# A change to a kernel

A Trainium2 kernel in raw Bass. Each change is traced through the code before it is run; then its result is given, and at the end why.

## The inputs

From the reference program:

~~~python
D_MODEL = 1024
BATCH = 1
SEQ = 512
DEPTH = 2
N_A = DEPTH // 2
N_B = DEPTH - N_A
N_HEADS = 16
HEAD_DIM = D_MODEL // N_HEADS
D_FF = 4 * D_MODEL
CONV_W = 3
Q_BLOCK = 128
N_MOD = 6
EPS = 1e-6
kernel_name = "yoco_shortconv_fox_adaln_trunk"
_drawn_inputs = setup_inputs
def setup_inputs(seed: int = 0) -> dict:
    key = jax.random.key(seed)
    ks = jax.random.split(key, 24)
    D, H, hd, FF = D_MODEL, N_HEADS, HEAD_DIM, D_FF
    nrm = lambda k, shape, s: jax.random.normal(k, shape, jnp.float32) * s
    gain = lambda k, shape: 1.0 + 0.05 * jax.random.normal(k, shape, jnp.float32)
    return {
        "x": nrm(ks[0], (BATCH, SEQ, D), 1.0),
        "c": nrm(ks[1], (BATCH, D), 1.0),
        "ada_w": nrm(ks[2], (DEPTH, D, N_MOD * D), 0.5 * D ** -0.5),
        "ada_b": nrm(ks[3], (DEPTH, N_MOD * D), 0.1),
        "norm_mix_g": gain(ks[4], (DEPTH, D)),
        "norm_mlp_g": gain(ks[5], (DEPTH, D)),
        "sc_w_in": nrm(ks[6], (N_A, D, 3 * D), D ** -0.5),
        "sc_conv": nrm(ks[7], (N_A, CONV_W, D), CONV_W ** -0.5),
        "sc_w_out": nrm(ks[8], (N_A, D, D), D ** -0.5),
        "kv_norm_g": gain(ks[9], (D,)),
        "w_kv": nrm(ks[10], (D, 2 * D), D ** -0.5),
        "k_norm_g": gain(ks[11], (hd,)),
        "w_f": nrm(ks[12], (D, H), 0.5 * D ** -0.5),
        "b_f": jax.random.uniform(ks[13], (H,), jnp.float32, 1.0, 6.0),
        "q_w": nrm(ks[14], (N_B, D, D), D ** -0.5),
        "q_norm_g": gain(ks[15], (N_B, hd)),
        "o_w": nrm(ks[16], (N_B, D, D), D ** -0.5),
        "mlp_w1": nrm(ks[17], (DEPTH, D, FF), D ** -0.5),
        "mlp_w2": nrm(ks[18], (DEPTH, FF, D), FF ** -0.5),
    }
def setup_inputs(seed=0):
    import zlib
    import numpy as np
    out = dict(_drawn_inputs(seed))
    spreads = {}
    factors = {'kv_norm_g': 8.0, 'k_norm_g': 8.0, 'w_f': 8.0, 'q_norm_g': 8.0}
    for name, (base, spread) in spreads.items():
        noise = np.random.default_rng([zlib.crc32(name.encode()), seed]).standard_normal(out[name].shape)
        drawn = base * np.exp(spread * noise) if base else spread * noise
        out[name] = __import__('jax').numpy.asarray(drawn.astype(out[name].dtype))
    for name, factor in factors.items():
        out[name] = (out[name] * factor).astype(out[name].dtype)
    return out
~~~

## The kernel

This version passes the check below. Parts that the changes do not touch are left out, as marked.

~~~python
from contextlib import ExitStack
import concourse.bass as bass
from concourse import mybir
F32 = mybir.dt.float32
F32R = mybir.dt.float32r
BF16 = mybir.dt.bfloat16
ALU = mybir.AluOpType
ACT = mybir.ActivationFunctionType
AX_X = mybir.AxisListType.X
P = 128
D = 1024
T = 512
KT = D // P
TT = T // P
FF = 4 * D
CH = FF // D
HEADS = 16
HD = D // HEADS
# ... lines 19 to 41 left out
G_SLOT = {"a11": 0, "s1": 1, "a12": 2, "a22": 3}
SUM_SLOT = {"s2": 0, "s3": 1, "s4": 2}
REGION_AFTER_LAST = [0, 1, 4, 5, 2, 3, 6, 7]
LAST_BANKS = [7, 0]
GROUP = 4
# ... lines 47 to 52 stand in the diff
KVQ_ORDER = [("k", 0), ("v", 0), ("k", 1), ("q", 0), ("q", 1), ("v", 1)]
KVQ_ORDER += [(kind, j) for j in range(2, KT) for kind in "kqv"]
BLOCK_OF = {name: KVQ + n for n, name in enumerate(KVQ_ORDER)}
NORM_ORDER = [(kind, j) for j in range(KT) for kind in "kq"]
NORM_OF = {name: n for n, name in enumerate(NORM_ORDER)}
# ... lines 58 to 75 left out
def yoco_trunk(nc, x_in, c_in, ada_w, ada_b, norm_mix_g, norm_mlp_g, sc_w_in, sc_conv, sc_w_out,
# ... lines 77 to 80 left out
    def size(shape, dt):
        n = 2 if dt == BF16 else 4
        for s in shape[1:]:
            n *= s
        return -(-n // 64) * 64
# ... lines 86 to 93 left out
    def stacked(offset, specs):
        made = []
        for name, shape, dt in specs:
            made.append(at(name, shape, dt, offset))
            offset += size(shape, dt)
        return made
# ... lines 100 to 102 left out
    h_hi, h_lo = stacked(region_h, [("h_hi", act3, F32R), ("h_lo", act3, F32R)])
    region_g = region(2 * size(act3, F32))
    g_hi, g_lo = stacked(region_g, [("g_hi", act3, F32R), ("g_lo", act3, F32R)])
    ada_first, = stacked(region_g, [("ada_first", [P, ADA_SLOTS, KT, 2, P], F32)])
# ... lines 107 to 118 left out
    x_rows, = stacked(region_kv, [("x_rows", [P, TT, D], F32)])
# ... lines 120 to 128 left out
    x_rms_last, = stacked(region_kv + 2 * size([P, 2, 2, T], F32) + 2 * size([P, PT_BLOCKS, P], F32),
                          [("x_rms_last", [P, T], F32)])
    region_w = region(2 * size([P, GROUP, KT, P], F32))
    region_vp = region(size([P, TT, 4, HD], F32))
# ... lines 133 to 138 left out
    region_qk = region(2 * size([P, 2, T], F32))
    ta, ty = stacked(region_qk, [("ta", [P, 2, T], F32), ("ty", [P, 2, T], F32)])
    qk, = stacked(region_qk, [("qk", [P, 2, 2, T], F32R)])
    region_tb = region(size([P, 2, T], F32))
    tb, = stacked(region_tb, [("tb", [P, 2, T], F32)])
    first_sq_hi, = stacked(region_tb, [("first_sq_hi", [P, T], F32R)])
    sq_lo, = stacked(region_tb + size([P, T], F32), [("sq_lo", [P, T], F32R)])
    region_tc = region(size([P, 2, T], F32))
    tc, = stacked(region_tc, [("tc", [P, 2, T], F32)])
    sq_hi, = stacked(region_tc + size([P, T], F32), [("sq_hi", [P, T], F32R)])
    region_tv = region(size([P, T], F32))
# ... lines 150 to 156 left out
    assert top[0] == region_tv + size([P, 2, T], F32)
    ident = new("ident", [P, P], F32)
    ones = new("ones", [P, P], F32)
    v_parts, = stacked(region_vp, [("v_parts", [P, TT, 4, HD], F32R)])
    spare_lo, = stacked(region_vp, [("spare_lo", [P, 1, KT, P], F32R)])
    spare_raw, = stacked(region_vp, [("spare_raw", [P, 1, KT, P], F32)])
# ... lines 163 to 168 stand in the diff
    cols = new("cols", [P, ROWS], F32)
    ada_bias = new("ada_bias", [P, 2 * NMOD * KT], F32)
    mod = new("mod", [P, 2 * NMOD * KT], F32)
    gains = new("gains", [P, 4, KT], F32)
    c_act = new("c_act", [P, KT], F32)
# ... lines 174 to 186 left out
    g_places = [(region_tb, region_kv + 2 * size(w2_shape, F32)), (region_vp, region_qk)]
# ... lines 188 to 194 left out
    gs_lo, = stacked(region_g + size([P, 2, 2, 2, T], F32) + size([P, 2, T], F32), [("gs_lo", sum_shape, F32R)])
# ... lines 196 to 214 left out
    with ExitStack() as ctx:
        banks = ctx.enter_context(nc.psum_tensor("bank", [P, 8, T], F32))
        bank = [banks[:, i, :] for i in range(8)]
        def sem(name):
            return ctx.enter_context(nc.semaphore(name))
# ... lines 220 to 223 left out
        ada_in = [[sem(f"ada_in{s}{half}") for half in range(2)] for s in range(ADA_SLOTS)]
# ... lines 225 to 231 left out
        raw_in = [sem(f"raw_in{s}") for s in range(GROUP)]
# ... lines 233 to 236 left out
        act_step = sem("act_step")
        vec_step = sem("vec_step")
        cols_pe = sem("cols_pe")
        cols_ok = sem("cols_ok")
# ... lines 241 to 246 stand in the diff
        ada_used = sem("ada_used")
        ada_folded = sem("ada_folded")
        acc_zero = sem("acc_zero")
        ada_turned = sem("ada_turned")
        ada_red = sem("ada_red")
        mod_ok = sem("mod_ok")
        ms_ok = sem("ms_ok")
# ... lines 254 to 256 left out
        x_ok = sem("x_ok")
# ... lines 258 to 269 left out
        hi_ok = sem("hi_ok")
        lo_ok = sem("lo_ok")
        pe_done = sem("pe_done")
        bank_free = sem("bank_free")
# ... lines 274 to 334 left out
        HALF = [slice(0, T // 2), slice(T // 2, T)]
        HALF_OUT = [slice(0, T), slice(T, 2 * T)]
        ALL = slice(0, T)
        SPLIT = 3
# ... lines 339 to 349 left out
        OWN = [slice(0, HD), slice(HD, P)]
        @block.sync
        def _(sp):
            def columns(w, c0=0):
                v = w.rearrange("(k p) n -> p k n", p=P)
                return lambda i: (v[:, :, c0 + i * P:c0 + (i + 1) * P] if isinstance(i, int)
                                  else v[:, :, bass.ds(i * P + c0, P)])
            def load_block(s, block):
                sp.dma_start(raw[:, s, :, :], block).then_inc(raw_in[s], 16)
            c_g = columns(sc_w_in[0], D)
            for t in range(TT):
                sp.dma_start(x_rows[:, t, :], x_in[0, t * P:(t + 1) * P, :]).then_inc(x_loaded[t], 16)
            ada_rows = ada_w[0].rearrange("(k p) n -> p k n", p=P)
            def ada_unit(e):
                if e >= ADA_SLOTS:
                    sp.wait_ge(ada_strip, (e - ADA_SLOTS + 1) * STRIPS)
                for half in range(2):
                    k = slice(half * STRIPS, (half + 1) * STRIPS)
                    for n in range(2):
                        c0 = n * D + e * P
                        sp.dma_start(ada_first[:, e % ADA_SLOTS, k, n, :], ada_rows[:, k, c0:c0 + P]
                                     ).then_inc(ada_in[e % ADA_SLOTS][half], 16)
            first_w = sc_w_in[0].rearrange("(k p) n -> p k n", p=P)
            for k in range(KT):
                ada_unit(k)
                sp.dma_start(first_raw[:, k, :], first_w[:, k, D:D + GROUP * P]).then_inc(
# ... lines 376 to 390 left out
            def ada_pair(s, layer, part, pair):
                rows = bass.ds(pair * 2, 2) if not isinstance(pair, int) else slice(2 * pair, 2 * pair + 2)
                at = bass.ds(part * D, D) if not isinstance(part, int) else slice(part * D, (part + 1) * D)
                sp.dma_start(ada_raw[:, s, :].rearrange("p (a c) -> p a c", a=2),
                             ada_w[layer].rearrange("(k p) n -> p k n", p=P)[:, rows, at]).then_inc(ada_more[s], 16)
            def blocks(first, n, source, ada=None):
                with sp.Fori(0, n // GROUP) as i:
                    for s in range(GROUP):
                        sp.wait_ge(pe_done, 4 * i + (first + s) - 3)
                        load_block(s, source(4 * i + s))
                        if ada and s % 2:
                            layer, part = ada
                            sp.wait_ge(ada_used, 4 * i + (first + s - 1) - 2 + 2 * KT)
                            ada_pair(s // 2, layer, part, 2 * i + s // 2)
            def one_group(first, n0, source, slot_free, ada=None):
                for s in range(GROUP):
                    sp.wait_ge(*slot_free(s))
                    load_block(s, source(n0 + s))
                    if ada and s % 2:
                        layer, part = ada
                        sp.wait_ge(ada_used, first + n0 + s - 1 - 2 + 2 * KT)
# ... lines 412 to 429 left out
            first_slots = lambda s: (lo_ok, WOUT + 6) if s == 1 else (pe_done, MLP0 + s - 3)
            def last_mlp():
                up = columns(mlp_w1[1])
                w2 = mlp_w2[1].rearrange("(k p) n -> p k n", p=P)
                def load_up(n):
                    if n < UPS:
                        sp.wait_ge(pe_done, (MLP1 if n >= GROUP else OUT + GROUP) + n - 3)
                        load_block((MLP1 + n) % GROUP, up(n))
# ... lines 438 to 447 left out
                sp.wait_ge(pe_done, OUT + 1)
# ... lines 449 to 454 left out
                for c in range(LAST):
                    n0 = GROUP * (c + 2)
                    load_up(n0)
                    load_down("b11", c + 1, "p1")
                    load_up(n0 + 1)
                    load_down("b21", c + 1, "p2")
                    load_up(n0 + 2)
# ... lines 462 to 479 stand in the diff
                sp.wait_ge(pe_done, WOUT + GROUP + s - 3)
                block = columns(sc_w_out[0])(GROUP + s)
                if s == 1:
                    sp.dma_start(spare_raw[:, 0, :, :], block).then_inc(raw_in[s], 16)
                else:
                    load_block(s, block)
                if s % 2:
                    sp.wait_ge(ada_used, WOUT + GROUP + s - 1 - 2 + 2 * KT)
                    ada_pair(s // 2, 0, 5, 2 + s // 2)
# ... lines 489 to 518 left out
            for (kind, j), b in BLOCK_OF.items():
# ... lines 520 to 530 left out
                sp.wait_ge(pe_done, b - 3)
# ... lines 532 to 538 left out
            for n in range(KT):
# ... lines 540 to 545 left out
                if n < GROUP:
                    sp.wait_ge(pe_done, OUT + n - 3)
                    load_block(n, o_block(n))
                    continue
                if n == GROUP:
                    rest_of_pair(KT - 1)
                    sp.wait_ge(pe_done, BLOCK_OF["q", KT - 1] + 1)
# ... lines 553 to 567 left out
        def _(pool):
# ... lines 569 to 605 left out
            for half in range(2):
                other, one = OWN[1 - half], OWN[1 - half].start
# ... lines 608 to 614 left out
            pool.wait_ge(lo_ok, BLOCK_OF["q", 1] + 1)
# ... lines 616 to 622 left out
        def _(pe):
            mm, turn = nc.tensor.matmul, nc.tensor.transpose
# ... lines 625 to 628 left out
            def part_of(b, s, out, hi, lo, tiles, ready=None, cols=ALL, weights=(w_hi, w_lo)):
                pe.wait_ge(lo_ok, b + 1)
                for k in tiles:
                    if ready:
                        ready(k)
                    last = products(out, weights[0][:, s, k, :], weights[1][:, s, k, :], hi, lo, k, cols)
                return last
            def dense(g, jj, hi, lo, ready=None, between=None):
                if not isinstance(g, int) or g > 0:
                    pe.wait_ge(bank_free, 4 * g + jj - 3)
# ... lines 639 to 645 left out
                last.then_inc(pe_done, 1)
# ... lines 647 to 650 left out
            def norm_sum(n, half):
# ... lines 652 to 657 left out
                mm(out, ones[:], tb[:, 1 - half, cols], start=False, stop=True).then_inc(norm_pe, 1)
            def last_blocks(b, hi, lo, n, weights=(w_hi, w_lo)):
# ... lines 660 to 663 left out
                blocks = [b - SPLIT + 1 + i for i in range(SPLIT)]
                for one in blocks:
                    pe.wait_ge(bank_free, one - 3)
                    part(one, bank[one % GROUP], range(KT), HALF[0]).then_inc(half_done, 1)
                for one in blocks:
# ... lines 669 to 675 left out
                    last.then_inc(pe_done, 1)
            def first_blocks(base, targets, n, third):
                def step(which, half, k):
# ... lines 679 to 684 left out
                    last = products(out, weights_hi(k), weights_lo(k), h_hi, h_lo, k, HALF[half])
                    if half and k == KT - 1:
                        last.then_inc(done, 1)
                for half in range(2):
# ... lines 689 to 698 left out
                    if half == 0:
                        b, out = third
                        pe.wait_ge(half_ok, SPLIT * (n - 1) + 2)
                        part_of(b, b % GROUP, out, h_hi, h_lo, range(KT), cols=HALF[0])
            def block_target(b, out):
                return out, lambda k: w_hi[:, b % GROUP, k, :], lambda k: w_lo[:, b % GROUP, k, :], pe_done, (lo_ok, b + 1)
            def ada_sums(n):
                first, last = FOLD_PARTS[n]
                cols_out = slice(0, KT * (last - first))
                pe.wait_ge(ada_folded, FOLDS[n])
                pe.wait_ge(ada_red, n)
                for i in range(STRIPS):
                    strip = mm(bank[FOLD_BANK[n]][32 * i:32 * i + 32, cols_out], fold_sum[:],
# ... lines 712 to 723 stand in the diff
            nb = 2 * NMOD * KT
            turn(bank[6][:, 0:nb], rows_b[:], ident[0:nb, 0:nb]).then_inc(cols_pe, 1)
            def inv_turn():
                pe.wait_ge(inv_ok, 1)
                for t in range(TT):
# ... lines 729 to 734 stand in the diff
                    pe.wait_ge(ada_in[e % ADA_SLOTS][half], 32 * (e // ADA_SLOTS + 1))
# ... lines 736 to 742 stand in the diff
            def unit_sum(e):
                pe.wait_ge(ada_taken, e + 1)
                for n in range(2):
                    c = n * KT + e
                    one = mm(bank[6][:, n:n + 1], ada_acc[:, c * P:(c + 1) * P], ones[:, 0:1], start=(n == 0),
                             stop=True, skip_group_check=True)
                one.then_inc(ada_turned, 1)
            def x_turn(j):
                if j == 4:
                    pe.wait_ge(cols_ok, 1)
                if j > 5:
                    pe.wait_ge(x_ok, j - 1)
                for t in range(TT):
                    if j == 0:
                        pe.wait_ge(x_loaded[t], 16)
                    v = turn(bank[X_BANK[j]][:, t * P:(t + 1) * P], x_rows[:, t, j * P:(j + 1) * P], ident[:])
# ... lines 759 to 764 left out
            def first_products(k, blocks=range(FIRST_BLOCKS)):
                pe.wait_ge(lo_ok if k % 2 else first_lo_ok, k // 2 + 1)
                pe.wait_ge(hh_ok, H_MIX0 + k + 1)
                for b in blocks:
                    if k == 0:
                        pe.wait_ge(x_ok, b + 1 if b < GROUP else KT)
                    high, low = first_weights(b, k)
                    to = bank[FIRST_BANK[b]]
                    mm(to, high, h_hi[:, k, :], start=(k == 0), stop=False)
                    mm(to, low, h_hi[:, k, :], start=False, stop=False)
                    pe.wait_ge(h_ok, H_MIX0 + k + 1)
                    last = mm(to, high, h_lo[:, k, :], start=False, stop=(k == KT - 1))
                    if k == KT - 1:
                        last.then_inc(pe_done, 1)
                if b == FIRST_BLOCKS - 1 and k % 2 and k < KT - 1:
                    last.then_inc(first_used, 1)
            pe.wait_ge(cols_ok, 2)
            for j in range(4):
                x_turn(j)
            pe.wait_ge(c_ok, 2)
            unit_strips(0, (0,))
# ... lines 786 to 797 stand in the diff
            first_products(0, range(1, 2))
            unit_sum(1)
# ... lines 800 to 814 stand in the diff
                dense(WOUT // GROUP, jj, g_hi, g_lo, (lambda k: pe.wait_ge(g_ok, G_CONV + k + 1)) if jj == 0 else None)
            ada_sums(ADA_MLP)
            for jj in range(GROUP - SPLIT):
                dense(WOUT // GROUP + 1, jj, g_hi, g_lo)
            pe.wait_ge(ada_red, ADA_GATE2)
            last_blocks(WOUT + KT - 1, g_hi, g_lo, 1)
            def open_mlp(first, h_base, n):
                pe.wait_ge(bank_free, first - 3)
                first_blocks(h_base, [block_target(first + i, bank[i]) for i in range(2)], n, (first + 2, bank[2]))
                part_of(first + 2, 2, bank[2], h_hi, h_lo, range(KT), cols=HALF[1]).then_inc(pe_done, 1)
            def mlp(first, h_base, g_base, n):
                def up(c):
                    layer(first // GROUP + 4 * c, 2, h_hi, h_lo, None)
# ... lines 828 to 831 left out
                pe.wait_ge(bank_free, first)
                ada_sums(ADA_GATE2)
                for jj in range(3, 2 * GROUP):
                    dense(g + jj // GROUP, jj % GROUP, h_hi, h_lo)
# ... lines 836 to 839 left out
                layer(first // GROUP + 4 * (CH - 1), 1, h_hi, h_lo, None)
                ada_sums(ADA_ALL)
                layer(first // GROUP + 4 * (CH - 1) + 1, 1, h_hi, h_lo, None)
# ... lines 843 to 845 left out
            def up_block(n):
                b = MLP1 + n
                pe.wait_ge(bank_free, MLP1 if n < GROUP + 2 else b - 1)
                part_of(b, b % GROUP, bank[6 + n % 2], h_hi, h_lo, range(KT)).then_inc(pe_done, 1)
# ... lines 850 to 868 left out
            def gate_turn():
                pe.wait_ge(mod_ok, M_MLP1)
                pe.wait_ge(bank_free, MLP1)
# ... lines 872 to 876 left out
            def last_mlp():
# ... lines 878 to 893 left out
                def x_of_region(r, b=None, tiles=range(TT)):
# ... lines 895 to 900 left out
                    else:
                        pe.wait_ge(bank_free, MLP1 + UPS)
# ... lines 903 to 963 left out
            def logits(h):
# ... lines 965 to 967 left out
                for qt in Q_TILES:
                    at_bank, c0 = LOGITS_AT[qt]
                    c0 += qt * P
                    mm(bank[at_bank][:, c0:c0 + P], ident_b[:], mask_b[:], start=(qt > 0), stop=False,
                       skip_group_check=True)
# ... lines 973 to 975 left out
                for qt in Q_TILES:
# ... lines 977 to 981 left out
                    mm(o, queries[:, 1, half, q_cols], keys[:, 1, half, 0:n], start=False, stop=True,
                       skip_group_check=True).then_inc(s_ok, 1)
# ... lines 984 to 993 left out
            def output(h):
# ... lines 995 to 1003 left out
                def add(kt, t, start=False, stop=False):
# ... lines 1005 to 1122 left out
        def _(act):
# ... lines 1124 to 1129 left out
            def split(g, jj, beside=0):
                g, jj = g + jj // GROUP, jj % GROUP
                act.wait_ge(raw_in[jj], 16 * g + (16 - 16 * beside))
                go(w_hi[:, jj, :, :], raw[:, jj, :, :], ACT.Copy).then_inc(hi_ok, 1)
            def split_spare():
                act.wait_ge(raw_in[1], 16 * (WOUT // GROUP + 1) + 16)
                go(spare_hi[:, 0, :, :], spare_raw[:, 0, :, :], ACT.Copy).then_inc(hi_ok, 1)
            def split_out(s):
                act.wait_ge(out_raw_in[s], 16)
                go(out_hi[:, s, :, :], out_raw[:, s, :, :], ACT.Copy).then_inc(hi_ok, 1)
# ... lines 1140 to 1151 left out
            def norm_root(n, half, cols):
                act.wait_ge(norm_pe, norm_no(n, half))
                sums = bank[4][:, 0:cols.stop - cols.start]
                link(go(ty[:, 0, cols], sums, ACT.Ln, bias=eps_col[:], scale=1.0 / D))
                go(ty[:, 0, cols], ty[:, 0, cols], ACT.Exp, scale=-0.5).then_inc(norm_y, 1)
                go(tc[:, 0, cols], sums, ACT.Identity, bias=eps_col[:], scale=1.0 / D).then_inc(norm_v, 1)
            def h_tile(m, j, hi, shift, cols=ALL):
                act.wait_ge(hs_ok, m + 1)
                if shift is None:
                    go(hi[:, j, cols], hs_slot(j, cols), ACT.Copy).then_inc(hh_ok, 1)
                else:
                    go(hi[:, j, cols], hs_slot(j, cols), ACT.Identity, bias=shift).then_inc(hh_ok, 1)
            def kv_tile(m, j, cols):
                act.wait_ge(hs_ok, m + 1)
                go(h_hi[:, j, cols], rms_tile(j, cols), ACT.Copy, scale=kv_gain(j)).then_inc(hh_ok, 1)
            def half_square(n, half, i, b):
# ... lines 1168 to 1170 left out
                else:
                    act.wait_ge(bank_free, b - SPLIT + 1 + i + 1)
# ... lines 1173 to 1176 left out
            def norm_in_halves(n, b, tile):
# ... lines 1178 to 1181 left out
                for m in range(2 * KT):
# ... lines 1183 to 1188 left out
                    if m == (KT - 1 if n == 1 else KT) and n != 3:
                        split((b + 3) // GROUP, (b + 3) % GROUP)
# ... lines 1191 to 1198 left out
            def token_square(t):
                act.wait_ge(x_loaded[t], 16)
                go(x_sq[:, t, :], x_rows[:, t, :], ACT.Square, accum_out=tok[:, 0, t:t + 1]).then_inc(ms_ok, 1)
            def x_tile(j):
                act.wait_ge(x_turned, j + 1)
                go(x[:, j, :], bank[X_BANK[j]][:], ACT.Copy).then_inc(x_ok, 1)
# ... lines 1205 to 1210 left out
            act.wait_ge(ms_ok, TT)
            link(go(tok[:, 1, :], tok[:, 0, :], ACT.Ln, bias=eps_col[:], scale=1.0 / D))
# ... lines 1213 to 1215 left out
            def split_first(k):
                act.wait_ge(raw_in[k // 2] if k % 2 else first_in[k // 2], 16)
                go(first_hi[:, k, :], first_raw[:, k, :], ACT.Copy).then_inc(hi_ok if k % 2 else first_hi_ok,
                                                                             2 if k == KT - 1 else 1)
                if k % 2 == 0:
                    act.wait_ge(*((spare_in[k // 2], 16) if k // 2 < KT // 2 - 1 else (raw_in[0], 32)))
                    go(spare_hi[:, 0, k:k + 2, :], spare_raw[:, 0, k:k + 2, :], ACT.Copy).then_inc(spare_hi_ok, 1)
            def first_tile(j):
# ... lines 1224 to 1242 stand in the diff
            def step_bg(g, jj, j):
                act.wait_ge(bank_free, 4 * g + jj - 1)
                z_t = z[:, bass.ds(j, 1), CONV - 1:] if not isinstance(j, int) else z[:, j:j + 1, CONV - 1:]
                go(ta[:, jj % 2, :].rearrange("p (a t) -> p a t", a=1), z_t, ACT.Copy,
                   scale=col(cols, j + (R_CONV + 2 * KT))).then_inc(conv0, 1)
                act.wait_ge(bank_free, 4 * g + jj + 1)
                go(tile3(g_hi, j), tb[:, jj % 2, :], ACT.Copy).then_inc(g_hi_ok, 1)
                split(g, jj + 3)
# ... lines 1251 to 1254 left out
            def step_proj(base, next_weights):
                def step(g, jj, j):
                    act.wait_ge(bank_free, 4 * g + jj + 1)
# ... lines 1258 to 1262 left out
            def into_stream(first, n):
                for j in range(KT - SPLIT):
                    if first == WOUT and j == 2:
                        after = lambda g, jj: split_spare()
                    elif first != OUT:
                        after = lambda g, jj: split(g, jj + 3)
# ... lines 1269 to 1272 left out
                if n == 3:
                    split((last + 1) // GROUP, (last + 1) % GROUP, 1)
# ... lines 1275 to 1280 left out
                if n == 2:
                    act.wait_ge(wf_loaded, 16)
                    act.wait_ge(wf_zero, 2)
                    go(wf_hi[:, :, 0:HEADS], wf_raw[:], ACT.Copy).then_inc(wf_hi_ok, 1)
# ... lines 1285 to 1287 left out
            def mlp(first, g_base):
                def step_up(c):
                    def step(g, jj, j):
                        act.wait_ge(pe_done, 4 * g + jj + 1)
                        act.wait_ge(bank_free, 4 * g + jj)
                        act.wait_ge(g_ok, KT * c + j + (g_base - 1))
                        go(ta[:, jj % 2, :], bank[jj][:], ACT.Relu).then_inc(bank_free, 1)
                        act.wait_ge(bank_free, 4 * g + jj + 1)
# ... lines 1296 to 1308 left out
            def last_mlp():
# ... lines 1310 to 1312 left out
                def squares(n):
                    b, c, high, k = MLP1 + n, n // GROUP, n // 2 % 2, n % 2
                    act.wait_ge(pe_done, b + 1)
                    act.wait_ge(bank_free, b)
# ... lines 1317 to 1320 left out
                    go(to, of[:].rearrange("p (a t) -> p a t", a=2), ACT.Relu).then_inc(bank_free, 1)
                    act.wait_ge(bank_free, b + 1)
                    go(to, to, ACT.Square).then_inc(squared, 1)
                def high_g(name, c):
# ... lines 1325 to 1333 left out
                    if name in SUM_SLOT:
                        if c:
                            act.wait_ge(product_done, 7 * (c - 1) + {"s2": 2, "s3": 5, "s4": 6}[name])
                        go(gs_hi[:, SUM_SLOT[name], :, :], gs_raw[:, SUM_SLOT[name], :, :],
                           ACT.Copy).then_inc(pair_hi_ok[PAIR_OF[name]], 1)
                    else:
                        go(ga_hi[c % 2][:, slots, :, :], ga_raw[c % 2][:, slots, :, :],
                           ACT.Copy).then_inc(pair_hi_ok[PAIR_OF[name]], 1)
                def high_w(name, c):
                    if c == LAST:
                        act.wait_ge(w2_summed, 4 * LAST + 1 + W2_GATED.index(name))
# ... lines 1345 to 1565 left out
        def _(dve):
            steps = [0]
            tt, stt, ts = nc.vector.tensor_tensor, nc.vector.scalar_tensor_tensor, nc.vector.tensor_scalar
# ... lines 1569 to 1572 left out
            def split(g, jj):
                g, jj = g + jj // GROUP, jj % GROUP
                dve.wait_ge(hi_ok, 4 * g + jj + 1)
                tt(w_lo[:, jj, :, :], raw[:, jj, :, :], w_hi[:, jj, :, :], ALU.subtract).then_inc(lo_ok, 1)
# ... lines 1577 to 1604 left out
            def scaled(m, j, gain, cols=ALL):
                if m >= 4:
                    dve.wait_ge(h_ok, m - 3)
                stt(out=hs_slot(j, cols), in0=x[:, j, cols], scalar=gain(j), in1=rms[:, cols], op0=ALU.mult,
                    op1=ALU.mult).then_inc(hs_ok, 1)
            def h_low(m, j, shift, hi, lo, cols=ALL):
                dve.wait_ge(hh_ok, m + 1)
                if shift is None:
                    tt(lo[:, j, cols], hs_slot(j, cols), hi[:, j, cols], ALU.subtract).then_inc(h_ok, 1)
                else:
                    stt(out=lo[:, j, cols], in0=hs_slot(j, cols), scalar=shift(j), in1=hi[:, j, cols],
                        op0=ALU.add, op1=ALU.subtract).then_inc(h_ok, 1)
            def times_rms(m, j, part):
                tt(rms_tile(j, part), x[:, j, part], rms[:, part], ALU.mult).then_inc(hs_ok, 1)
            def kv_low(m, j, part):
                dve.wait_ge(hh_ok, m + 1)
                stt(out=h_lo[:, j, part], in0=rms_tile(j, part), scalar=kv_gain(j), in1=h_hi[:, j, part],
                    op0=ALU.mult, op1=ALU.subtract).then_inc(h_ok, 1)
            def query_tile(j):
                dve.wait_ge(h_ok, H_Q + j - 3)
                dve.wait_ge(hs_ok, H_Q)
                ts(hs_slot(j, ALL), rms_tile(j, ALL), gains[:, 2, j:j + 1], mcol(1, 0, j), ALU.mult,
                   ALU.add).then_inc(hs_ok, 1)
            def query_low(j):
                h_low(H_Q + j, j, None, g_hi, g_lo)
            def half_tile(n, half, i, b, layer, part):
                cols, one, j = HALF[half], b - SPLIT + 1 + i, KT - SPLIT + i
                if half == 0:
                    dve.wait_ge(half_done, SPLIT * (n - 1) + i + 1)
                else:
                    dve.wait_ge(pe_done, one + 1)
                    dve.wait_ge(bank_free, one)
                stt(out=x[:, j, cols], in0=bank[4 * half + one % GROUP][:, cols], scalar=mcol(layer, part, j),
                    in1=x[:, j, cols], op0=ALU.mult, op1=ALU.add).then_inc(bank_free if half else half_ok, 1)
            def half_add(n, half, i):
# ... lines 1640 to 1643 left out
                tt(ssum[:, cols], ssum[:, cols], tb[:, (i + 1 + half) % 2, cols], ALU.add).then_inc(ss_ok, 1)
            def norm_in_halves(n, b, layer, part, scale, low):
# ... lines 1646 to 1653 left out
                for half in range(2):
# ... lines 1655 to 1667 left out
                    if half == 0:
                        if n == 2:
                            split((b + 2) // GROUP, (b + 2) % GROUP)
                        if n == 1:
                            split((b + 3) // GROUP, (b + 3) % GROUP)
                        norm_end(n, 1, HALF[1])
            def ada_fold(part, used):
                dve.wait_ge(ada_used, used)
                one = part if isinstance(part, int) else bass.ds(part, 1)
                acc = (ada_acc[:, part * D:(part + 1) * D] if isinstance(part, int)
                       else ada_acc[:, bass.ds(part * D, D)])
                to = (fold[:, part, :, :].rearrange("p k s -> p (k s)") if isinstance(part, int)
                      else fold[:, bass.ds(part, 1), :, :].rearrange("p a k s -> p (a k s)"))
                nc.vector.tensor_reduce(to, acc.rearrange("p (b c) -> p b c", c=32), AX_X, ALU.add,
                                        apply_transpose=True).then_inc(ada_folded, 1)
            def ada_finish(n, layer):
# ... lines 1684 to 1686 left out
                tt(mod[:, part], bank[FOLD_BANK[n]][:, 0:KT * (last - first)], ada_bias[:, part],
                   ALU.add).then_inc(ada_red, 1)
                dve.wait_ge(ada_red, n + 1)
            def gain(n, layer, part, row, count, tiles=(0, KT)):
                k = (layer * NMOD + part) * KT
                stt(out=gains[:, n, tiles[0]:tiles[1]], in0=mod[:, k + tiles[0]:k + tiles[1]], scalar=1.0,
                    in1=cols[:, row + tiles[0]:row + tiles[1]], op0=ALU.add, op1=ALU.mult).then_inc(mod_ok, 1)
                dve.wait_ge(mod_ok, count)
            def unit_acc(e):
                return ada_acc[:, 0:2 * D].rearrange("p (a e c) -> p a e c", a=2, e=UNITS)[:, :, e, :]
            def unit_take(e):
# ... lines 1698 to 1708 stand in the diff
                       ALU.subtract).then_inc(spare_lo_ok, 1)
            def unit_gain(e):
                both = lambda t: t[:, 0:2 * KT].rearrange("p (a b) -> p a b", a=2)[:, :, e:e + 1]
                dve.wait_ge(ada_turned, e + 1)
                tt(both(mod), bank[6][:, 0:2].rearrange("p (a b) -> p a b", a=2), both(ada_bias),
                   ALU.add).then_inc(ada_red, 1)
                dve.wait_ge(ada_red, e + 1)
                gain(0, 0, 1, R_MIX, e + 1, (e, e + 1))
            def first_tile(j):
                if j >= 4:
                    dve.wait_ge(h_ok, H_MIX0 + j - 3)
                dve.wait_ge(x_ok, j + 1)
                dve.wait_ge(inv_turned, 1)
                stt(out=hs_slot(j, ALL), in0=x[:, j, :], scalar=gains[:, 0, j:j + 1], in1=bank[4][:], op0=ALU.mult,
                    op1=ALU.mult).then_inc(hs_ok, 1)
            def first_low(j):
                h_low(H_MIX0 + j, j, lambda i: mcol(0, 0, i), h_hi, h_lo)
# ... lines 1726 to 1732 left out
            link(ts(c_tmp[:], c_tmp[:], 1.0, None, ALU.add))
            link(nc.vector.reciprocal(c_tmp[:], c_tmp[:]))
            tt(c_act[:], cols[:, R_C:R_C + KT], c_tmp[:], ALU.mult).then_inc(c_ok, 1)
            dve.wait_ge(wide_zero, 1)
            dve.wait_ge(c_ok, 1)
            nc.vector.tensor_copy(c_wide[:, :, 0:1], c_act[:].rearrange("p (k a) -> p k a", a=1)).then_inc(c_ok, 1)
            dve.wait_ge(norm_y, 1)
            total, y, half_y2, inv = (tok[:, n, :] for n in range(4))
            link(stt(out=half_y2, in0=y, scalar=-0.5, in1=y, op0=ALU.mult, op1=ALU.mult))
            ts(total, total, 1.0 / D, EPS, ALU.mult, ALU.add).then_inc(norm_v, 1)
            dve.wait_ge(norm_v, 1)
            link(tt(half_y2, half_y2, total, ALU.mult))
            stt(out=inv, in0=half_y2, scalar=1.5, in1=y, op0=ALU.add, op1=ALU.mult).then_inc(inv_ok, 1)
            for k in range(KT):
                unit_take(k)
                unit_gain(k)
# ... lines 1749 to 1755 stand in the diff
            link(ts(q_gain[:], cols[:, R_QN:R_QN + 1], -HD ** -0.5, None, ALU.mult))
            link(ts(k_gain[:], cols[:, R_KN:R_KN + 1], -1.0, None, ALU.mult))
            link(nc.vector.tensor_reduce(fold_sum[:], ident[:].rearrange("p (r c) -> p c r", c=32), AX_X, ALU.add))
            dve.wait_ge(x_turned, KT)
            link(nc.vector.memset(z[:, :, 0:CONV - 1], 0.0))
            nc.vector.memset(ssum[:], 0.0).then_inc(ada_used, 2 * KT)
            def ada_step(g, jj, k, part):
                s, half = jj // 2, jj % 2
                acc = (ada_acc[:, part * D:(part + 1) * D] if isinstance(part, int)
                       else ada_acc[:, bass.ds(part * D, D)])
                dve.wait_ge(ada_more[s], 16 * g + 16)
                dve.wait_ge(ada_used, 4 * g + jj + 2 * KT)
# ... lines 1768 to 1775 stand in the diff
                ada_step(g, jj, j, 3)
                dve.wait_ge(pe_done, 4 * g + jj + 1)
                dve.wait_ge(bank_free, 4 * g + jj)
                z_t = z[:, bass.ds(j, 1), CONV - 1:]
                tt(z_t, bank[jj][:].rearrange("p (a t) -> p a t", a=1), z_t, ALU.mult).then_inc(bank_free, 1)
                split(g, jj + 3)
            def step_bg(g, jj, j):
                s = jj % 2
                acc = ta[:, s, :].rearrange("p (a t) -> p a t", a=1)
                dve.wait_ge(conv0, j + 1)
                stt(out=acc, in0=z[:, bass.ds(j, 1), 1:T + 1], scalar=col(cols, j + (R_CONV + KT)), in1=acc,
                    op0=ALU.mult, op1=ALU.add).then_inc(conv1, 1)
                dve.wait_ge(conv1, j + 1)
                stt(out=acc, in0=z[:, bass.ds(j, 1), 0:T], scalar=col(cols, j + R_CONV), in1=acc,
                    op0=ALU.mult, op1=ALU.add).then_inc(conv2, 1)
                dve.wait_ge(pe_done, 4 * g + jj + 1)
                dve.wait_ge(conv2, j + 1)
                tt(tb[:, s, :], bank[jj][:], ta[:, s, :], ALU.mult).then_inc(bank_free, 1)
                ada_step(g, jj, j, 4)
                dve.wait_ge(g_hi_ok, j + 1)
                dve.wait_ge(bank_free, 4 * g + jj + 1)
                tt(tile3(g_lo, j), tb[:, s, :], tile3(g_hi, j), ALU.subtract).then_inc(g_ok, 1)
                split(g, jj + 3)
# ... lines 1799 to 1804 left out
            def step_proj(layer, part, base, next_weights, behind=0):
                def step(g, jj, j):
                    dve.wait_ge(pe_done, 4 * g + jj + 1)
                    dve.wait_ge(bank_free, 4 * g + jj)
                    of = bank[4] if isinstance(g, int) and 4 * g + jj == OUT + GROUP else bank[jj]
                    stt(out=tile3(x, j), in0=of[:], scalar=mcol(layer, part, j), in1=tile3(x, j),
                        op0=ALU.mult, op1=ALU.add).then_inc(bank_free, 1)
# ... lines 1812 to 1820 left out
            def into_stream(first, n, layer, part, before_second_group=None):
# ... lines 1822 to 1847 left out
                if n == 2:
                    dve.wait_ge(wf_hi_ok, 1)
                    tt(wf_lo[:, :, 0:HEADS], wf_raw[:], wf_hi[:, :, 0:HEADS], ALU.subtract).then_inc(wf_ok, 1)
# ... lines 1851 to 1858 left out
            def mlp(layer, first, g_base):
                def step_up(c, ada):
                    def step(g, jj, j):
                        s = jj % 2
                        dve.wait_ge(bank_free, 4 * g + jj + 1)
                        tt(tb[:, s, :], ta[:, s, :], ta[:, s, :], ALU.mult).then_inc(g_a, 1)
                        dve.wait_ge(g_a, KT * c + j + (g_base - KT + 1))
                        dve.wait_ge(g_hi_ok, KT * c + j + (g_base + 1))
                        tt(tile3(g_lo, j), tb[:, s, :], tile3(g_hi, j), ALU.subtract).then_inc(g_ok, 1)
# ... lines 1868 to 1875 left out
                def step_down(c, ada):
                    add = step_proj(layer, 5, None, None)
# ... lines 1878 to 1948 left out
            def normalize(h):
                for first in (0, 2):
# ... lines 1951 to 1953 left out
                    for i in range(first, first + 2):
# ... lines 1955 to 1957 left out
                        one = ts(p, p, p_inv[:, s:s + 1], None, ALU.mult)
# ... lines 1959 to 2068 left out
            def g_sum(name, c):
# ... lines 2070 to 2072 left out
                if name == "s1":
                    dve.wait_ge(squared, GROUP * c + GROUP)
                    dve.wait_ge(g_summed, 4 * c + G_SUM_AT["s3"])
                    one = tt(a21, a21, a22, ALU.add)
                elif name == "s2":
# ... lines 2078 to 2080 left out
                    one = tt(s2, a21, a11, ALU.subtract)
                elif name == "s3":
# ... lines 2083 to 2085 left out
                    one = tt(s3, a11, a21, ALU.subtract)
                else:
# ... lines 2088 to 2090 left out
                    one = tt(s4, a12, s2, ALU.subtract)
# ... lines 2092 to 2100 left out
            def low_g(name, c):
                wait_high(name, c)
                if name in SUM_SLOT:
                    s = SUM_SLOT[name]
                    one = tt(gs_lo[:, s, :, :], gs_raw[:, s, :, :], gs_hi[:, s, :, :], ALU.subtract)
                else:
                    slots = {"a11": slice(0, 2) if c == LAST else slice(0, 1), "s1": slice(1, 2), "a2": slice(2, 4)}[name]
                    one = tt(ga_lo[c % 2][:, slots, :, :], ga_raw[c % 2][:, slots, :, :], ga_hi[c % 2][:, slots, :, :],
                             ALU.subtract)
                one.then_inc(pair_ok[PAIR_OF[name]], 1)
            def w_sum(name, c):
# ... lines 2112 to 2114 left out
                if name == "t1":
                    dve.wait_ge(w2_in["t3"], 16 * (c + 1))
                    dve.wait_ge(w2_in["b11"], 16 * (c + 1))
                    one = tt(t1, b12, b11, ALU.subtract)
                elif name == "t2":
                    dve.wait_ge(w2_in["b22"], 16 * (c + 1))
                    dve.wait_ge(w2_summed, 4 * c + W2_SUM_AT["t1"])
                    one = tt(t2, b22, t1, ALU.subtract)
                elif name == "t3":
                    one = tt(b12, b22, b12, ALU.subtract)
                else:
                    dve.wait_ge(w2_in["b21"], 16 * (c + 1))
                    dve.wait_ge(w2_summed, 4 * c + W2_SUM_AT["t2"])
                    one = tt(t4, b21, t2, ALU.subtract)
# ... lines 2129 to 2133 left out
            def take(i, c):
# ... lines 2135 to 2139 left out
                if c == 0 and i not in (4, 5):
                    one = nc.vector.tensor_copy(to, of)
                else:
                    dve.wait_ge(taken, 7 * c + (-6, -1, -2, -3, 3, 2, 0)[i])
                    one = tt(to, of, to, ALU.add)
# ... lines 2145 to 2251 left out
~~~

## The check

Each version is built for the chip and then run in the instruction-level simulator with its race detector on. The run must end, and the outputs must be finite and agree with the reference within bounds. A version can fail by a data race, a semaphore race, a deadlock, NaN or inf, wrong values, a read of memory that it has not written, or a refusal by the build. The simulator fills memory that was never written with NaN and refuses most reads of bytes that still belong to an earlier tile.

## Change 1, to the kernel above

~~~diff
--- before.py
+++ after.py
@@ -47,6 +47,7 @@
 UNITS = KT
 FIRST_BLOCKS = GROUP + 1
 FIRST_BANK = [0, 1, 2, 3, 5]
+STEPPED = (5, 7)
 ADA_SLOTS = 4
 X_BANK = [0, 1, 2, 3, 7, 5, 7, 5]
 STRIPS = 4
@@ -163,6 +164,10 @@
     spare_hi, = stacked(region_kv + size([P, KT, T + CONV - 1], F32) + size([P, NMOD * D], F32) + size([P, 2, 2 * D], F32),
                         [("spare_hi", [P, 1, KT, P], F32R)])
     spare = (spare_hi, spare_lo)
+    region_ty = region_qk + size([P, 2, T], F32)
+    beside_hi, = stacked(region_tb, [("beside_hi", [P, 1, KT, P], F32R)])
+    beside_lo, = stacked(region_ty, [("beside_lo", [P, 1, KT, P], F32R)])
+    beside_raw, = stacked(region_ty, [("beside_raw", [P, 1, KT, P], F32)])
     region_rows = region(2 * size([P, P], F32))
     rows_a, rows_b = stacked(region_rows, [("rows_a", [ROWS, P], F32), ("rows_b", [2 * NMOD * KT, P], F32)])
     fold, fold_sum = stacked(region_rows, [("fold", [P, NMOD, KT, STRIPS], F32), ("fold_sum", [P, P // STRIPS], F32)])
@@ -241,6 +246,7 @@
         silu_e = sem("silu_e")
         c_ok = sem("c_ok")
         ada_strip = sem("ada_strip")
+        ada_stepped = sem("ada_stepped")
         ada_taken = sem("ada_taken")
         wide_zero = sem("wide_zero")
         first_used = sem("first_used")
@@ -462,18 +468,28 @@
                     load_down("t3", c + 1, "p7")
                     load_down("b22", c + 1, "p3")
                     load_up(n0 + 3)
-            for s in range(1, GROUP):
-                sp.wait_ge(*((first_used, s + 1) if s < GROUP - 1 else (pe_done, GROUP)))
-                load_block(s, c_g(GROUP + s))
-                if s == 1:
-                    sp.wait_ge(ms_ok, TT)
-                    ada_pair(0, 0, 2, 0)
-                if s == 2:
-                    ada_pair(1, 0, 2, 1)
+            sp.wait_ge(first_used, 2)
+            load_block(1, c_g(GROUP + 1))
+            sp.dma_start(beside_raw[:, 0, :, :], c_g(GROUP + 3)).then_inc(raw_in[3], 16)
+            sp.wait_ge(ms_ok, TT)
+            ada_pair(0, 0, 2, 0)
+            sp.wait_ge(first_used, 3)
+            load_block(2, c_g(GROUP + 2))
+            ada_pair(1, 0, 2, 1)
+            x_v = columns(sc_w_in[0], 2 * D)
+            sp.wait_ge(pe_done, FIRST_BLOCKS)
+            load_block(0, x_v(0))
             for s in range(2):
                 sp.wait_ge(ada_used, 2 * KT + 2 * s + 2)
                 ada_pair(s, 0, 2, 2 + s)
-            blocks(KT, KT, columns(sc_w_in[0], 2 * D), (0, 3))
+            for n in range(KT):
+                s = n % GROUP
+                if n:
+                    sp.wait_ge(pe_done, KT + n - 3)
+                    load_block(s, x_v(n))
+                if s % 2:
+                    sp.wait_ge(ada_used, 3 * KT + n - 3)
+                    ada_pair(s // 2, 0, 3, n // 2)
             blocks(2 * KT, KT, columns(sc_w_in[0], 0), (0, 4))
             blocks(WOUT, GROUP, columns(sc_w_out[0]), (0, 5))
             for s in range(GROUP):
@@ -712,12 +728,9 @@
                                fold[:, first:last, :, i], start=True, stop=True, skip_group_check=True)
                 strip.then_inc(ada_turned, 1)
             zeros = c_wide[:].rearrange("p k a -> p (k a)")
-            def keep_busy(n, wide=True):
-                for i in range(n):
-                    mm(bank[0][:] if wide else bank[0][:, 0:2 * P], ones[:] if wide else zeros[:, 0:P],
-                       x_rows[:, 0, 0:T] if wide else zeros, start=True, stop=True, skip_group_check=True)
             pe.wait_ge(wide_zero, 1)
-            keep_busy(10, False)
+            for _ in range(10):
+                mm(bank[0][:, 0:2 * P], zeros[:, 0:P], zeros, start=True, stop=True, skip_group_check=True)
             pe.wait_ge(consts, C_ONES)
             pe.wait_ge(rows_in, 16 * 3)
             turn(bank[7][:, 0:R_MLP], rows_a[0:R_MLP, :], ident[0:R_MLP, 0:R_MLP]).then_inc(cols_pe, 1)
@@ -729,6 +742,7 @@
                     v = turn(bank[4][:, t * P:(t + 1) * P], tok[:, 3, t:t + 1].broadcast_to([P, P]), ident[:])
                 v.then_inc(inv_turned, 1)
             def unit_strips(e, halves=(0, 1)):
+                halves = (1,) if e in STEPPED else halves
                 if e:
                     pe.wait_ge(ada_red, e)
                 for half in halves:
@@ -736,7 +750,7 @@
                     for i in range(STRIPS):
                         k = half * STRIPS + i
                         strip = mm(bank[6][32 * i:32 * i + 32, 0:2 * P], c_wide[:, k, :],
-                                   ada_first[:, e % ADA_SLOTS, k, :, :], start=(half == 0), stop=(half == 1),
+                                   ada_first[:, e % ADA_SLOTS, k, :, :], start=(half == 0 or e in STEPPED), stop=(half == 1),
                                    skip_group_check=True)
                         if half:
                             strip.then_inc(ada_strip, 1)
@@ -786,12 +800,10 @@
             x_turn(4)
             unit_strips(0, (1,))
             inv_turn()
+            unit_sum(0)
             x_turn(5)
-            unit_sum(0)
             x_turn(6)
             x_turn(7)
-            pe.wait_ge(x_ok, 1)
-            keep_busy(1)
             unit_strips(1, (0,))
             first_products(0, range(0, 1))
             unit_strips(1, (1,))
@@ -800,15 +812,18 @@
             first_products(0, range(2, FIRST_BLOCKS))
             for k in range(1, KT - 1):
                 unit_strips(k + 1)
-                first_products(k, range(0, 1))
+                opened = 3 if k + 1 in STEPPED or k + 2 in STEPPED else 1
+                first_products(k, range(0, opened))
                 unit_sum(k + 1)
-                first_products(k, range(1, FIRST_BLOCKS))
+                first_products(k, range(opened, FIRST_BLOCKS))
             first_products(KT - 1)
             pe.wait_ge(rows_more, 16 * 8)
             pe.wait_ge(x_ok, KT)
             turn(bank[7][:, 0:ROWS], rows_a[:], ident[0:ROWS, 0:ROWS]).then_inc(cols_pe, 1)
-            for jj in range(FIRST_BLOCKS - GROUP, GROUP):
+            for jj in range(FIRST_BLOCKS - GROUP, GROUP - 1):
                 dense(1, jj, h_hi, h_lo)
+            pe.wait_ge(bank_free, GROUP)
+            part_of(KT - 1, 0, bank[GROUP - 1], h_hi, h_lo, range(KT), weights=(beside_hi, beside_lo)).then_inc(pe_done, 1)
             layer(2, 3 * KT // GROUP - 2, h_hi, h_lo, None)
             ada_sums(ADA_GATE)
             for jj in range(GROUP):
@@ -1224,19 +1239,25 @@
                 h_tile(H_MIX0 + j, j, h_hi, mcol(0, 0, j))
             split_first(0)
             x_tile(5)
+            first_tile(0)
             x_tile(6)
-            first_tile(0)
             x_tile(7)
             for k in range(1, KT):
                 split_first(k)
                 first_tile(k)
             split(1, 1)
+            split(1, 2)
+            def split_beside():
+                act.wait_ge(raw_in[3], 32)
+                go(beside_hi[:, 0, :, :], beside_raw[:, 0, :, :], ACT.Copy).then_inc(hi_ok, 1)
             def step_cg(g, jj, j):
                 act.wait_ge(pe_done, 4 * g + jj + 1)
                 of = bank[FIRST_BANK[j] if j < FIRST_BLOCKS else jj]
                 go(z[:, bass.ds(j, 1), CONV - 1:] if not isinstance(j, int) else z[:, j:j + 1, CONV - 1:],
                    of.rearrange("p (a t) -> p a t", a=1), ACT.Copy).then_inc(bank_free, 1)
-                if j >= 3:
+                if j == 1:
+                    split_beside()
+                if j >= FIRST_BLOCKS:
                     split(g, jj + 3)
             def step_xv(g, jj, j):
                 split(g, jj + 3)
@@ -1698,11 +1719,27 @@
                 acc = unit_acc(e)
                 sums = bank[6][:, 0:2 * P].rearrange("p (a c) -> p a c", a=2)
                 dve.wait_ge(ada_strip, (e + 1) * STRIPS)
-                nc.vector.tensor_copy(acc, sums).then_inc(ada_taken, 1)
+                if e in STEPPED:
+                    dve.wait_ge(ada_stepped, STRIPS * (STEPPED.index(e) + 1))
+                    tt(acc, sums, acc, ALU.add).then_inc(ada_taken, 1)
+                else:
+                    nc.vector.tensor_copy(acc, sums).then_inc(ada_taken, 1)
+            def unit_steps(e, first):
+                acc = unit_acc(e)
+                dve.wait_ge(ada_in[e % ADA_SLOTS][0], 32 * (e // ADA_SLOTS + 1))
+                for k in range(first, first + 2):
+                    row = ada_first[:, e % ADA_SLOTS, k, :, :]
+                    if k == 0:
+                        one = ts(acc, row, c_act[:, 0:1], None, ALU.mult)
+                    else:
+                        dve.wait_ge(ada_stepped, STRIPS * STEPPED.index(e) + k)
+                        one = stt(out=acc, in0=row, scalar=c_act[:, k:k + 1], in1=acc, op0=ALU.mult, op1=ALU.add)
+                    one.then_inc(ada_stepped, 1)
             def split_first(k):
                 dve.wait_ge(hi_ok if k % 2 else first_hi_ok, k // 2 + 1)
                 tt(first_lo[:, k, :], first_raw[:, k, :], first_hi[:, k, :],
                    ALU.subtract).then_inc(lo_ok if k % 2 else first_lo_ok, 2 if k == KT - 1 else 1)
+            def split_first_spare(k):
                 if k % 2 == 0:
                     dve.wait_ge(spare_hi_ok, k // 2 + 1)
                     tt(spare_lo[:, 0, k:k + 2, :], spare_raw[:, 0, k:k + 2, :], spare_hi[:, 0, k:k + 2, :],
@@ -1749,7 +1786,13 @@
                 first_tile(k)
                 split_first(k)
                 first_low(k)
+                split_first_spare(k)
+                if k + 2 in STEPPED:
+                    unit_steps(k + 2, 0)
+                if k + 1 in STEPPED:
+                    unit_steps(k + 1, 2)
             split(1, 1)
+            split(1, 2)
             dve.wait_ge(cols_pe, 3)
             nc.vector.tensor_copy(cols[:, R_MLP:ROWS], bank[7][:, R_MLP:ROWS]).then_inc(cols_ok, 1)
             dve.wait_ge(cols_ok, 3)
@@ -1768,8 +1811,13 @@
                 stt(out=acc, in0=ada_raw[:, s, half * D:(half + 1) * D], scalar=col(c_act, k), in1=acc,
                     op0=ALU.mult, op1=ALU.add).then_inc(ada_used, 1)
             dve.wait_ge(acc_zero, 1)
+            def split_beside():
+                dve.wait_ge(hi_ok, KT)
+                tt(beside_lo[:, 0, :, :], beside_raw[:, 0, :, :], beside_hi[:, 0, :, :], ALU.subtract).then_inc(lo_ok, 1)
             def step_cg(g, jj, j):
-                if j >= 3:
+                if j == 1:
+                    split_beside()
+                if j >= FIRST_BLOCKS:
                     split(g, jj + 3)
                 ada_step(g, jj, j, 2)
             def step_xv(g, jj, j):
~~~

### Trace

1. The hunks, in order.
 - Constants: `STEPPED = (5, 7)`.
 - Memory: `beside_hi` over region_tb; `beside_lo` and `beside_raw` together over the second half of region_qk (the bytes of `ty`).
 - Semaphore: new `ada_stepped`.
 - SP: the loop over slots 1..3 becomes explicit. Block 7 goes to `beside_raw` after `first_used` 2, still incrementing `raw_in[3]`. Block 8 is issued at `pe_done` 5, and the xv loads are unrolled.
 - PE: `keep_busy` becomes a plain loop of ten and loses its later call. Stepped units run only half 1. `unit_sum(0)` moves ahead of `x_turn(5)`. `opened` is 1 or 3. Block 7 uses the beside weights.
 - ACT: `first_tile(0)` moves before `x_tile(6)`; `split(1, 2)` is hoisted; `split_beside` runs at j = 1; ordinary splits start at j = 5.
 - DVE: `unit_steps`, a summing `unit_take`, the spare split moved later, and the same split changes as on ACT.

2. Sizes. `[P,1,KT,P]` F32 is 8*128*4 = 4096 bytes, equal to `size([P,2,T],F32)` = 2*512*4. `beside_hi` fills region_tb, and `beside_raw` fills the second half of region_qk. No region grows. `beside_lo` is written in place over `beside_raw` by an elementwise subtract of the same shape and dtype width, so each element is read before it is replaced.

3. Does the PE/DVE division of units 5 and 7 add up? For e = 5, `halves = (1,)` gives k = 4..7, with strip i on partitions 32*i and `start` true for each. Each strip lies in its own quadrant, and by the Trainium skill's PSUM page a start clears only the bank times the quadrants written, so the strips do not clear each other. `ada_strip` still rises by 4 per unit.
 DVE supplies k = 0..3: `unit_steps(5, 0)` after k = 3 and `unit_steps(5, 2)` after k = 4. `ada_stepped`: k=0 makes 1; k=1 waits 1, makes 2; k=2 waits 2; k=3 waits 3, makes 4. `unit_take(5)` waits 4*(0+1) = 4. For unit 7 the trips run after k = 5 and k = 6, with waits 5, 6, 7, and the take waits 8. `unit_sum` multiplies by `ones` over all partitions, so per-partition products plus strip rows give the right total. The sum has one PSUM and one SBUF input, which is legal.

4. Can slots of `ada_first` be refilled under DVE's reads? Units 5 and 7 use slots 1 and 3. The next occupants would be units 9 and 11, which do not exist since `ada_unit(k)` runs for k < 8. The DVE wait of `32 * (5 // 4 + 1)` = 64 matches two units of two DMAs each. That question has its answer.

5. Does the moved `unit_sum(0)` or `first_tile(0)` deadlock? PE needs `ada_taken` 1, from `unit_take(0)`, which needs `ada_strip` 4 from the strips just before and `inv_ok`'s predecessors on DVE; no x tile 5 is involved. ACT's `x_tile(5)` needs `x_turn(5)`, then `first_tile(0)` needs `hs_ok` from DVE, which needs `ada_turned` 1 and `inv_turned` 1. `x_turn(6)` waits `x_ok` 5, already given. Everything advances. The later spare split sits behind `first_low(k)`, which needs only ACT's `first_tile(k)`; ACT's spare copy precedes that. No cycle.

6. Block numbering. `lo_ok` after the first blocks: k = 1, 3, 5 give 1 each and k = 7 gives 2, total 5. `split(1,1)` makes 6, `split(1,2)` 7, the beside split 8; block 7 waits `lo_ok` 8. `hi_ok` runs alike, and `split_beside` waits `hi_ok` KT = 8. At j = 5, `split(1, 4)` is block 8, and j = 7 gives block 10, so `step_xv` resumes at 11. Block 7's `bank_free` wait of 4 equals 4+3-3, and bank 3 is the one `step_cg` reads for j = 7.

7. The xv loads. n = 1: `pe_done` 6 and `ada_used` 22; the old formula with first = 8, s = 1 gave 8+0-2+16 = 22. n = 7: old 4+8+2-2+16 = 28, new 24+7-3 = 28. n = 0 waits `pe_done` 5 = KT-3. Matching throughout.

8. Memory under the beside buffers. The printed `step_bg` first writes `tb` after `pe_done` of blocks past 16, so PE has finished block 7. Whether `hs_slot` lies on the bytes of `ty` is in left-out lines; nothing is concluded from it.

9. Now the count on `raw_in[3]`. Before the change, slot s of the c_g group was loaded after `(first_used, s + 1) if s < GROUP - 1 else (pe_done, GROUP)`. Each wait covered the first-weight DMA that shares the same semaphore: slot 1 shares `raw_in[1]` with k = 3, and `first_used` 2 means `first_products(3)` ended; slot 2 shares with k = 5, `first_used` 3; slot 3 shares with k = 7, `pe_done` 4. After the change the new DMA `beside_raw ... .then_inc(raw_in[3], 16)` is issued on `first_used` 2 only.
 What waits on that semaphore? `split_first(7)`: `act.wait_ge(raw_in[k // 2] if k % 2 else first_in[k // 2], 16)`, that is `raw_in[3]` >= 16 for `first_raw[:, 7, :]`. Is this wait ordered before the beside DMA? `first_used` 2 follows `first_products(3)`, which needs `lo_ok` and `hh_ok` only through k = 3. ACT's `split_first(7)` comes four trips later. PE's `unit_strips(4)` before it involves unit 4's loads, not the k = 7 weights.

10. Could SP's own order supply it? SP issues the k = 7 first-weight DMA earlier, behind `ada_strip` 16, and no printed line waits for its completion. The Trainium skill's DMA page says completion is not FIFO per issuing engine and that two DMAs in flight on one semaphore can meet a wait with mixed increments. So the k = 7 load's +16 and the beside load's +16 may be in flight together, and ACT's wait for 16 can be met by either. Lines 376 to 390 are left out and could hold a wait, but none is visible.
 By contrast `raw_in[0]`, also shared, likely stays ordered: the change does not move the last spare load.

11. Consequence. The wait of 16 can pass while `first_raw[:, 7, :]` is still arriving, and the beside increment is unordered with that wait. The data race on `first_raw` follows from the same cause. The hoisted `split(1, 2)` has no such gap: `raw_in[2]`'s second load still waits `first_used` 3.

12. Forecast. The arithmetic, banks and counts hold. The one visible fault is `raw_in[3]`, whose second load lost its `pe_done` 4 guard and now runs unordered against ACT's wait for the first. The semaphore race would be met before any wrong value. A pass would require a hidden wait in the unprinted SP lines.

Verdict before the run: it fails with a semaphore race (chance of passing: 21 in 100).

### Result

The version failed with a semaphore race.

~~~text
SemaphoreRace: Activation (I-7195) waits for semaphore $131 raw_in3 >= 16, which can be met by SP (I-198) (incremented it to 16) and also by SP (I-209) (incremented it to 32): on hardware the wait may pass after either.
~~~

## Trying a fix

Steps 9 and 10 found this: Activation (I-7195) is the `raw_in3 >= 16` wait of `split_first(7)`. SP (I-198), the k = 7 first-weight load, makes 16. SP (I-209), the `beside_raw` load, makes 32 with only `first_used` 2 behind it. SP must observe the first 16 before it issues the second load.

~~~diff
--- before.py
+++ after.py
@@ -471,4 +471,5 @@
             sp.wait_ge(first_used, 2)
             load_block(1, c_g(GROUP + 1))
+            sp.wait_ge(raw_in[3], 16)
             sp.dma_start(beside_raw[:, 0, :, :], c_g(GROUP + 3)).then_inc(raw_in[3], 16)
             sp.wait_ge(ms_ok, TT)
~~~

The second increment is now ordered after the one that ACT's wait counts, which is enough even though ACT may wait later. All totals stay: `split_beside` needs 32 and block 11 needs 48. The new wait needs only a load already issued, so it closes no cycle. The main risk is a fault hidden so far: an unprinted early use of the bytes under `beside_raw` or `beside_hi`. Chance of passing: 77 in 100.

The patched version passed the check.

The run confirms that no race, wrong value or fault beneath the beside buffers remains that the check catches; it was not run on a chip. The patch cures the fault and keeps the early split of block 7. SP gives up issuing its later loads until the first count has arrived. That I-198 is the k = 7 load is only likely: its `.then_inc(` target is left out. No other printed place needs mending.

## Why change 1 failed

The Trainium skill's DMA page gives the hardware side: two DMAs in flight on one semaphore can meet a wait with mixed engine increments. For the wait itself, an uncounted increment is safe when it is ordered after that wait or after the increments that it counted.

Before the change, slot 3's second load waited `(pe_done, GROUP)`, which needs the products of k = 7 and so follows ACT's wait.

On a chip ACT could split part-landed weights and give wrong values (not run); by the DMA page this is real harm.

The trace in hindsight. The forecast before the first run was right, by the real cause. Steps 9 and 10 decided it, and what they say of `raw_in[3]` holds. Recounts agree: `hi_ok` 5, 6, 7, 8; `ada_used` 22 and 28; `ada_stepped` 4 and 8.

Step 10 left open whether lines 376 to 390 hold a wait; the failing run shows that none orders the two loads. Its remark on `raw_in[0]` rests on the spare load's place, which is not printed, so it is a guess. Step 8 left `hs_slot` against the bytes of `ty` open; the patched version, which keeps the load ahead of `ada_pair(0, 0, 2, 0)`, ran without a conflict there. Step 12 named no second fault, and none showed.

To carry over. When a DMA sharing a semaphore with an earlier load is issued sooner, check that its new guard follows the consumer's wait on the earlier count, or the earlier load's own completion, not merely some earlier tile's use.
